# A change to a kernel

A Trainium2 kernel in Tile. Each change is traced through the code before it is run; then its result is given, and at the end why.

## The inputs

From the reference program:

~~~python
D_MODEL = 1024
BATCH = 1
SEQ = 512
DEPTH = 1
N_META = 16
EPS = 1e-6
ATT_HEADS = 8
ATT_HEAD_DIM = 64
ATT_WIDTH = ATT_HEADS * ATT_HEAD_DIM
Q_BLOCK = 128
HGRN_HEADS = 8
HGRN_K = 128
HGRN_V = 128
HGRN_KEY_WIDTH = HGRN_HEADS * HGRN_K
HGRN_WIDTH = HGRN_HEADS * HGRN_V
HGRN_CHUNK = 64
N_GROUPS = 4
EXPERTS_PER_GROUP = 8
N_EXPERTS = N_GROUPS * EXPERTS_PER_GROUP
TOP_K = 2
EXPERT_FF = 512
MOE_BLOCK = 128
IN_SIZES = (ATT_WIDTH, ATT_WIDTH, ATT_WIDTH, ATT_HEADS, HGRN_KEY_WIDTH, HGRN_KEY_WIDTH, HGRN_WIDTH, HGRN_WIDTH, D_MODEL, D_MODEL)
IN_WIDTH = sum(IN_SIZES)
D_FF = 2816
FOURIER_GROUPS = 8
FOURIER_GROUP_DIM = 64
D_FOURIER = FOURIER_GROUPS * FOURIER_GROUP_DIM
D_SCONV = 512
SCONV_WIDTH = 3
DN_HEADS = 4
DN_HEAD_DIM = 128
D_DN = DN_HEADS * DN_HEAD_DIM
DN_CONV_WIDTH = 3
CHUNK = 64
N_BRANCH = 3
PROJ_SIZES = (D_FOURIER, 3 * D_SCONV, 3 * D_DN, D_DN, 2 * DN_HEADS, 2 * DN_HEADS, N_BRANCH * D_MODEL)
_drawn_inputs = setup_inputs
def setup_inputs(seed=0):
    out = dict(first_inputs(seed))
    for name, value in second_inputs(seed + 1).items():
        if name != "x":
            out[name + "_2"] = value
    return out
def setup_inputs(seed=0):
    import zlib
    import numpy as np
    out = dict(_drawn_inputs(seed))
    spreads = {}
    factors = {'hgrn_norm_w': 3.416, 'b_router_group': 6.093, 'b_router_expert': 4.662, 'dn_norm_2': 3.91}
    for name, (base, spread) in spreads.items():
        noise = np.random.default_rng([zlib.crc32(name.encode()), seed]).standard_normal(out[name].shape)
        drawn = base * np.exp(spread * noise) if base else spread * noise
        out[name] = jnp.asarray(drawn.astype(out[name].dtype))
    for name, factor in factors.items():
        out[name] = (out[name] * factor).astype(out[name].dtype)
    return out
~~~

## The kernel

This version passes the check below. Parts that the changes do not touch are left out, as marked.

~~~python
import numpy as np
from contextlib import ExitStack
from collections import deque
from itertools import chain
import concourse.bass as bass
import concourse.tile as tile
from concourse import mybir
F32 = mybir.dt.float32
F32R = mybir.dt.float32r
I32 = mybir.dt.int32
U8 = mybir.dt.uint8
BF = mybir.dt.bfloat16
AF = mybir.ActivationFunctionType
OP = mybir.AluOpType
AX = mybir.AxisListType
PSUM = bass.MemoryType.PSUM
P = 128
D = 1024
KT = D // P
NM = 16
S = 512
NT = S // P
T = NM + S
HT = T // 2
# ... lines 25 to 27 left out
NE = 32
# ... lines 29 to 49 left out
def fourier_tables():
    n = np.arange(HT)[None, :]
    tok = np.zeros((P, 2, 5, HT))
    for r in range(2):
        t = 2 * np.arange(HT)[:, None] + r
        a = 2.0 * np.pi * ((t * n) % T) / T
        for j, f in enumerate((np.cos(a), -np.sin(a))):
# ... lines 57 to 61 left out
    ch = np.zeros((P, 2, P))
    for j, f in enumerate((np.cos(a), np.sin(a))):
        for g in (0, 64):
            ch[g : g + 64, j, g : g + 64] = f / np.sqrt(T * 64.0)
    return tok.astype(np.float32), ch.astype(np.float32)
def shape_constants():
# ... lines 68 to 70 left out
    f = {
        "ident": (p == c),
        "ones": np.ones((P, P)),
# ... lines 74 to 91 left out
    for d in (f, fm, fd):
        off, cols, n = {}, [], 0
        for k, v in d.items():
            v = np.asarray(v, np.float32)
            off[k] = (n, v.shape[1])
            cols.append(v)
            n += v.shape[1]
        arrays.append(np.ascontiguousarray(np.concatenate(cols, 1)))
        offs.append(off)
    return arrays, offs
class Builder:
# ... lines 103 to 108 stand in the diff
            kw.setdefault("reuse_waits", "tile")
        return (es or self.es).enter_context(self.tc.tile_pool(name=name, bufs=bufs, **kw))
    def nm(self, s):
        self.uid += 1
        return f"{s}_{self.uid}"
    def t(self, pool, shape, dt=F32, tag=None, name=None):
        n = name or tag
        return pool.tile(list(shape), dt, tag=tag or name, name=self.nm(n))
    def dump(self, name, ap, view=None):
        if name in self.dbg:
            dst = self.dbg[name]
            self.nc.sync.dma_start(view(dst) if view else dst, ap)
# ... lines 121 to 123 left out
        self.C = {}
# ... lines 125 to 151 left out
    def constants(self, pool, j):
        src = self.io[f"consts{j}"]
        ct = self.t(pool, tuple(src.shape), name=f"consts{j}")
        self.nc.sync.dma_start(ct, src)
        for k, (a, w) in self.io["const_off"][j].items():
            self.C[k] = ct[:, a : a + w]
    def banks(self, g, x, s):
# ... lines 159 to 161 left out
        self.ps = self.pool("psum", 1, self.pes, space=PSUM)
    def ptile(self, tag, shape):
        return self.ps.tile(shape, F32, tag=tag, name=self.nm(tag), bufs=self.nb[tag])
# ... lines 165 to 168 left out
    def p1(self):
        return self.ptile("s", [P, 512])
    def ln_exp_table(self, after):
        nc = self.nc
        with self.tc.issue_after(after.ins):
# ... lines 174 to 183 left out
    def after(self, i, j):
        self.tc.add_manual_dep(
            i.ins, j.ins.name, mybir.DependencyInfo(mybir.DependencyClass.NoSync, mybir.DependencyReason.DATA), reason="table")
    def act(self, *args, **kw):
        i = self.nc.scalar.activation(*args, **kw)
        self.after(i, self.table)
        self.last_table_use = i
        return i
# ... lines 192 to 194 left out
    def slab(self, src, r0, kt, c0, ncol, pool=None, share=False):
        nc = self.nc
        wp = pool or self.wp
        def v(x):
            return x[:, : kt * ncol].rearrange("p (k c) -> p k c", k=kt)
        raw = v(wp.tile([P, self.WF], F32, tag="raw", name=self.nm("raw"), bufs=2 if pool else self.raws))
        hi = v(self.t(wp, (P, self.WF), F32R, tag="whi"))
        lo = v(self.t(wp, (P, self.WF), F32R, tag="wlo"))
        nc.sync.dma_start(raw, src[r0 : r0 + kt * P, c0 : c0 + ncol].rearrange("(k p) c -> p k c", p=P))
        self.parts = [], []
        step = max(1, 1024 // ncol)
        for a in range(0, kt, step):
            b = min(kt, a + step)
            self.parts[0].append(nc.scalar.copy(hi[:, a:b], raw[:, a:b]))
            lo_engine = nc.gpsimd if share and (a or share == 2) else nc.vector
            self.parts[1].append(lo_engine.tensor_tensor(lo[:, a:b], raw[:, a:b], hi[:, a:b].bitcast(F32), OP.subtract))
        return hi, lo
    def mm3(self, outs, w, kt, c0, m, x, slices):
        self.run(self.mm3_steps(outs, w, kt, c0, m, x, slices))
    @staticmethod
    def run(steps):
        for _ in steps:
            pass
    def mm3_steps(self, outs, w, kt, c0, m, x, slices, step=2):
        nc = self.nc
        wh, wl = w
        xh, xl = x
        for k in range(kt):
            if k and k % step == 0:
# ... lines 224 to 230 stand in the diff
    def split(self, hi, lo, src):
        self.nc.scalar.copy(hi, src)
        self.nc.vector.tensor_tensor(lo, src, hi.bitcast(F32), OP.subtract)
    def gemm(self, src, r0, kt, c0, ncols, x, full, evac, slabw=256, big=False):
        slabw = min(slabw, self.WF // kt)
        for s0 in range(0, ncols, slabw):
            wd = min(slabw, ncols - s0)
            w = self.slab(src, r0, kt, c0 + s0, wd)
            for m in range(0, wd, P):
                self.tile_mm(w, kt, m, x, full, lambda ap: evac((s0 + m) // P, ap), big)
    def slabs(self, src, r0, kt, c0, ncols):
        wd = min(ncols, self.WF // kt // P * P)
        nxt = self.slab(src, r0, kt, c0, wd)
        for s0 in range(0, ncols, wd):
            w = nxt
            for m in range(0, wd, P):
                if m + P == wd and s0 + wd < ncols:
                    nxt = self.slab(src, r0, kt, c0 + s0 + wd, wd)
                yield w, m, (s0 + m) // P
    def tile_mm(self, w, kt, m, x, full, evac, big=False):
        self.run(self.tile_steps(w, kt, m, x, full, evac, big))
    def tile_steps(self, w, kt, m, x, full, evac, big=False):
        if full:
            p = self.pg()
            yield from self.mm3_steps([p[:, 0, :HT], p[:, 1, :HT]], w, kt, m, P, x, [(0, HT), (HT, T)])
            evac(p[:, :, :HT])
        else:
            p = self.pg()[:, 0] if big else self.p1()
            n = x[0].shape[-1]
            yield from self.mm3_steps([p[:, :]], w, kt, m, P, x, [(n - S, n)])
            evac(p[:, :])
# ... lines 262 to 265 left out
    def block1(self, mix_es, h2es):
        nc, tc, io = self.nc, self.tc, self.io
        with ExitStack() as es:
# ... lines 269 to 276 left out
            with ExitStack() as e2:
                tp = self.pool("b1n", 2, e2)
                xt = tp.tile([P, KT, T], F32, tag="xt", name="xt", bufs=1)
                def load(j):
                    (a, b), = self.cols(T, j)
# ... lines 282 to 285 left out
                tiles = self.slabs(io["w_in"], 0, KT, 2568, 1024)
                tiles = chain([next(tiles)], tiles)
# ... lines 288 to 292 left out
            with ExitStack() as e2:
                self.mixers(e2, es, tiles)
# ... lines 295 to 299 left out
    def norm_split(self, tp, h, wcol, x, half):
        nc = self.nc
        (a, b), = self.cols(T, half)
        t = lambda tag: self.t(tp, (P, b - a), tag=tag)
        ss = t("ss")
        nc.scalar.activation(ss, h[:, 0, a:b], AF.Square)
        for k in range(1, KT):
            sq = t("sq")
            nc.scalar.activation(sq, h[:, k, a:b], AF.Square)
# ... lines 309 to 311 left out
        nc.tensor.matmul(p, self.C["ones"], ss, start=True, stop=False)
        nc.tensor.matmul(p, self.C["ones"], sq, start=False, stop=True)
        r = t("r")
        self.act(r, p, AF.Ln, scale=1.0 / D, bias=self.eps)
        self.act(r, r, AF.Exp, scale=-0.5)
# ... lines 317 to 321 left out
    def interleave(a, b, ratio):
        end = object()
        acc = 0.0
        while next(a, end) is not end:
# ... lines 326 to 330 left out
    def mixers(self, es, oes, tiles):
        nc, io, u = self.nc, self.io, self.u
# ... lines 333 to 339 left out
        two_ = [(next(tiles), self.pg()) for _ in range(2)]
        for j, cs in enumerate(self.cols(T)):
# ... lines 342 to 345 left out
        for w, c, m in tiles:
# ... lines 347 to 350 left out
        self.filled, self.hg, self.at, self.late = set(), {}, {}, None
# ... lines 352 to 354 left out
        some = lambda n: [self.gate_item(*g) for _, g in zip(range(n), gates)]
# ... lines 356 to 364 left out
        def hgrn():
            for j in range(4):
                need(("h", j))
                yield from self.hgrn_pair(hw, 2 * j, *self.hg[j])
                self.heads = 2 * j + 2
        def att():
            for j in range(4):
                while ("a", j) not in self.filled:
                    yield
                yield from self.att_pair(self.aw, j, *self.at[j])
# ... lines 375 to 378 left out
        while cores:
            for c in list(cores):
                if next(c, end) is end:
# ... lines 382 to 395 left out
    def filler(self, items):
        items = list(items)
        def load():
            for i, (f, src, key, ok) in enumerate(items):
                if ok():
                    items.pop(i)
                    return f, key, self.slab(*src)
        nxt = load()
        while nxt:
            f, key, w = nxt
            nxt = load()
            yield from f(w)
# ... lines 408 to 412 left out
    def gate_item(self, n, m):
        nc = self.nc
        def ev(p):
# ... lines 416 to 420 left out
            self.act(e, e, AF.Exp, scale=-1.0)
            self.act(e, e, AF.Ln, bias=1.0)
            nc.gpsimd.tensor_tensor(x, x, e, OP.subtract)
            def end():
                i = self.act(x, x, AF.Exp)
# ... lines 426 to 428 left out
        return lambda w: self.tile_steps(w, KT, 0, self.u, False, ev, True), self.w_tile((4616, 5640, 6664)[n] + m * P), ("g", n, m), lambda: True
    def flush(self, after=None):
        end, self.late = self.late, None
        if end:
            i = end()
            if after:
                self.after(i, after)
    def att_items(self, j):
# ... lines 437 to 439 left out
        def tile(shape, tag, full, ev):
            def f(w):
                x = self.t(self.aw, shape, tag=tag)
                st.append(x)
                return self.tile_steps(w, KT, 0, self.u, full, lambda p: ev(x, p), not full)
            return f
        return [
            (tile((P, S), "qa", False, lambda x, p: nc.scalar.mul(x, p, 0.125)), self.w_tile(j * P), None, ok),
            (tile((P, T), "ka", True, lambda x, p: nc.scalar.copy(self.two(x), p)), self.w_tile(512 + j * P), None, ok),
            (tile((P, 5, P), "va", True, lambda x, p: self.to_token_major(self.hq, p, x, 0)), self.w_tile(1024 + j * P), ("a", j), ok),
        ]
    def hgrn_items(self, hq, j):
# ... lines 452 to 454 left out
        for kind, c0 in ((0, 1544), (1, 3592)):
            for m in (0, 1):
                def f(w, kind=kind, m=m):
                    if m == 0:
                        st.append(self.t(hq, (P, 2, S), tag="q") if kind == 0 else self.t(hq, (P, 5, 256), tag="vt"))
                    x = st[-1]
                    if kind == 0:
                        ev = lambda p: nc.scalar.mul(x[:, m], p, float(np.float32(128 ** -0.5)))
                    else:
                        ev = lambda p: self.to_token_major(hq, p, x, m)
                    return self.tile_steps(w, KT, 0, self.u, kind == 1, ev, kind == 0)
                items.append((f, self.w_tile(c0 + 256 * j + m * P), ("h", j) if kind and m else None, lambda: self.heads >= 2 * j - 2))
        return items
    def att_setup(self, ap_, es):
        nc, io, C, V = self.nc, self.io, self.C, self.V
# ... lines 470 to 505 left out
    def att_out(self, xp):
# ... lines 507 to 514 left out
        for w, c, m in self.slabs(self.io["w_attn_out"], 0, 4, 0, D):
# ... lines 516 to 518 left out
            def ev(p):
# ... lines 520 to 538 left out
        nc, C, cd, ct = self.nc, self.C, self.cd, self.ct
# ... lines 540 to 611 left out
        nc, C, V = self.nc, self.C, self.V
# ... lines 613 to 719 left out
            nc.tensor.matmul(pn[:, :], C["ones"], sq, start=True, stop=True)
# ... lines 721 to 724 left out
    def block1_out(self, es):
        nc, io = self.nc, self.io
# ... lines 727 to 729 left out
        for w, c, m in self.slabs(io["w_hgrn_out"], 0, KT, 0, D):
# ... lines 731 to 734 left out
            def ev(p):
# ... lines 736 to 738 left out
            if m == KT - 1:
                first = self.slab(io["w_o"], 0, 1, 0, D)
# ... lines 741 to 744 left out
        raw = self.t(self.mr, (P, 2, D), tag="raw")
# ... lines 746 to 748 left out
        hi = self.mw.tile([P, D], F32R, tag="whi", name=self.nm("whi"), bufs=HL)
# ... lines 750 to 758 left out
        return self.t(pool, (P, 2, D), tag="raw")
# ... lines 760 to 779 left out
    def proj_residual(self, first):
        nc, io, h2 = self.nc, self.io, self.h2
# ... lines 782 to 786 left out
        def slab(k):
            if not k:
                return [a[:, 0] for a in first]
            if not raws:
                raws.extend(self.raw_slabs(io["w_o"][k * P : min(k + 2, KT) * P]))
            return self.split_slab(raws.pop(0))
# ... lines 793 to 816 left out
    def pow_rstd(self, dst, ss, scale=1.0 / D):
# ... lines 818 to 832 left out
    def route(self, rp):
        nc, io, C, V = self.nc, self.io, self.C, self.V
# ... lines 835 to 852 left out
        T, Lg, Lt, ca, cb, sq, fac, hi, lo, cl, st = ([] for _ in range(11))
# ... lines 854 to 896 left out
        add = self.adds
# ... lines 898 to 938 left out
        last = tt(keyg, key0.rearrange("p a b -> p (a b)").unsqueeze(1).to_broadcast([P, 8, 2 * NT]),
# ... lines 940 to 960 left out
        for n, src in enumerate((key0, gates)):
# ... lines 962 to 981 left out
        nc, C = self.nc, self.C
# ... lines 983 to 1012 left out
    def experts(self, es, early, routing):
        nc, io, C = self.nc, self.io, self.C
        self.mr3 = self.pool("moer3", RAWS3, es, side="right")
        xp = self.pool("ex", 2, es, side="right")
        self.nraw, self.held, self.wants, self.pe = 0, {}, deque(), None
# ... lines 1018 to 1070 left out
        for pr in range(NE // 2):
            last = pr == NE // 2 - 1
            ph = self.pg()
            def first(a, b):
# ... lines 1075 to 1094 left out
            with self.in_order():
                first(KT - 2, KT)
            if pr % 2:
                sx = sxn if not last else None
# ... lines 1099 to 1108 left out
            nc.scalar.activation(hs, hv[0], AF.Silu)
            nc.vector.tensor_tensor(hs, hs, hv[1], OP.mult)
            with self.in_order():
                for _ in range(3):
# ... lines 1113 to 1123 left out
        for c in range(2):
# ... lines 1125 to 1127 left out
            y.append(gated(py, gs))
        self.run(self.scatter([(os_, y)]))
        self.banks(2, 0, 4)
    def overflow(self):
        nc, tc, io, C = self.nc, self.tc, self.io, self.C
        tt, ts, stt = nc.vector.tensor_tensor, nc.vector.tensor_scalar, nc.vector.scalar_tensor_tensor
        count = nc.values_load(self.maxcount[0:1, 0:1], min_val=0, max_val=S)
        a, b, w, y = (x[:, r] for x in [self.raw_tile() for _ in range(2)] for r in range(2))
# ... lines 1136 to 1141 left out
        with tc.If(count > CAP):
# ... lines 1143 to 1148 left out
            with tc.For_i(CAP, count, CAP):
# ... lines 1150 to 1154 left out
                with tc.For_i(0, NE, 1) as e:
                    ts(kb, kr, base, None, OP.subtract)
# ... lines 1157 to 1177 left out
                    nc.scalar.activation(hu, ph[:ROWS, 0], AF.Silu)
# ... lines 1179 to 1198 left out
    def enter(self, xt, tp, rs, split):
        nc, h2 = self.nc, self.h2
        ss = self.t(tp, (P, 2, NT), name="css")
        for j in range(0, NT, 2):
            col = lambda a, n, i: a[:, n, i : i + 1]
            sq = lambda x, n, i: nc.scalar.activation(tp.tile([P, D], BF, tag="sq", name=self.nm("sq"), bufs=1), x, AF.Square, accum_out=col(ss, n, i))
            for i in range(j, j + 2):
                q = sq(h2[:, i], 0, i)
                if i == 0:
                    for x in split[0][0]:
                        self.after(q, x)
            for i in range(j, j + 2):
                m = nc.vector.tensor_tensor(xt[:, i], h2[:, i], self.nrow[:, 0], OP.mult)
                if j:
                    self.after(m, last)
# ... lines 1214 to 1218 left out
            for i in range(j, j + 2):
                last = nc.vector.scalar_tensor_tensor(h2[:, i], xt[:, i], col(rs, 1, i), self.nrow[:, 1], OP.mult, OP.mult)
            if j == 0:
                for x in split[1][0]:
                    self.after(x, q)
                yield
            for x in split[1][1][j // 2 : j // 2 + 1]:
                self.after(x, r)
        self.pow_rstd(rs[:, 0], ss[:, 0])
    def meta2(self):
# ... lines 1229 to 1236 left out
        for k in range(KT):
            nc.tensor.matmul(p[:, :NM], self.C["ones"], x[:, k], start=k == 0, stop=k == KT - 1)
# ... lines 1239 to 1244 left out
    def to_features(self, src, i, put):
        pt = self.pg()
        for k in range(KT):
            self.nc.tensor.transpose(pt[:, k // 4, (k % 4) * P : (k % 4 + 1) * P], src[:, k * P : (k + 1) * P], self.C["ident"])
        for a in range(2):
            put(4 * a, pt[:, a].rearrange("p (k t) -> p k t", k=4))
    def enter_steps(self, h, x, xt, rs):
# ... lines 1252 to 1257 left out
        for i in range(NT):
            nc.scalar.mul(xt[:, i], xt[:, i], rs[:, 0, i : i + 1])
            self.to_features(xt[:, i], i, lambda k, p: nc.scalar.copy(h[:, k : k + 4, c(i)], p))
# ... lines 1261 to 1300 left out
    def block2(self):
        nc, V, io = self.nc, self.V, self.io
# ... lines 1303 to 1305 left out
        with ExitStack() as es:
# ... lines 1307 to 1309 left out
            self.u2 = x
# ... lines 1311 to 1320 left out
                next(enter)
                nc.sync.dma_start(h[:, :, :NM], io["m2T"].rearrange("(k p) t -> p k t", p=P))
                self.split(x[0][:, :, :NM], x[1][:, :, :NM], self.meta)
                pre = self.enter_steps(h, x, xt, rs)
                next(pre)
                self.run(enter)
            hp = self.pool("ffh", 1, fes)
# ... lines 1328 to 1334 stand in the diff
            self.weave(gemm, [(3, step(ch[0])), (9, uf(0)), (14, step(ch[0])), (15, uf(1))])
            fes.close()
            def leave():
                self.dump("hb1", h, fm)
                res.close()
                hes.close()
                ses.close()
                self.release_h2()
                self.h = self.merged = self.t(self.pool("b2r", 1, es, side="right"), (P, KT, S), name="hres")
            gemm, acc = self.mixer2(res, ses, ch[1], first, leave)
            xp = self.pool("b2z", 1, es)
            x3 = (self.t(xp, (P, KT, S), F32R, name="x3h"), self.t(xp, (P, KT, S), F32R, name="x3l"))
# ... lines 1347 to 1354 stand in the diff
            self.weave(gemm, [(3, step(ch[0]))])
            self.run(ch[1])
            ses.close()
            res.close()
    def cols(self, n, half=None):
        if half is not None:
            return [(half * n // 2, (half + 1) * n // 2)]
        return [(0, HT), (HT, T)] if n == T else [(0, S)]
    def prod(self, w, kt, m, x, n, half, evac):
        cs = self.cols(n, half)
        if len(cs) == 2:
            p = self.pg()
            o = [p[:, 0, :HT], p[:, 1, :HT]]
            v = p[:, :, :HT]
            view = self.two
        else:
            (a, b), = cs
            v = (self.p1() if half is not None else self.pg()[:, 0])[:, : b - a]
            o = [v]
# ... lines 1374 to 1379 stand in the diff
        n = 0
        for _ in steps:
            n += 1
            while calls and calls[0][0] <= n:
                calls.pop(0)[1]()
        for _, f in calls:
            f()
    def norm_pool(self, es):
        self.np = self.pool("nrm", 2, es, side="right")
        self.sumsq, self.lastsq = [None, None], [None, None]
    def square_sum(self, y, n, k, half):
        nc = self.nc
        for j in range(2) if half is None else (half,):
            (a, b), = self.cols(n, j)
            if k == 0:
                self.sumsq[j] = self.t(self.np, (P, b - a), tag="s")
                nc.scalar.activation(self.sumsq[j], y[:, a:b], AF.Square)
            else:
                sq = self.t(self.np, (P, b - a), tag="q" if k < KT - 1 else "l")
                nc.scalar.activation(sq, y[:, a:b], AF.Square)
                if k < KT - 1:
                    nc.gpsimd.tensor_tensor(self.sumsq[j], self.sumsq[j], sq, OP.add)
                else:
                    self.lastsq[j] = sq
    def norm_chain(self, h, ys, n, half, gout, gin, x, then):
        nc = self.nc
# ... lines 1406 to 1450 stand in the diff
            self.first.append(self.slab(wi, 0, KT, c, 256, share=2))
            parts.append(self.parts)
        self.first_split = parts
    def ffn(self, es, n, x, H, acc, wi, wo, pre):
        nc = self.nc
        tp = self.pool("fft", 2, es)
        def finish(i, sa, su, view, half):
            a, b = self.cols(n, half)[0][0], self.cols(n, half)[-1][1]
            nc.vector.tensor_tensor(view(sa), view(sa), su, OP.mult)
            self.split(H[0][:, i, a:b], H[1][:, i, a:b], sa[:, a:b])
        def unit(i, w, half=None, ahead=None):
            if half is None:
                for m in (0, 1):
                    sa = self.t(tp, (P, n), tag="sa")
                    def ev(p, view):
                        self.last_fn = nc.scalar.activation(view(sa), p, AF.Silu)
                    yield from self.prod(w[1], KT, m * P, x, n, half, ev)
                    if m and ahead:
                        ahead()
# ... lines 1470 to 1486 stand in the diff
        for part, nf in enumerate(parts):
            end = part == len(parts) - 1
            gate = None
            for s0 in range(0, nf, 2):
                c0 = (f0 + s0) * P
                nxt = []
                if part or s0:
                    gate = gate or self.slab(wi, 0, KT, c0, 256)
                    w = (self.slab(wi, 0, KT, self.FF + c0, 256), gate)
                    ahead = lambda: nxt.append(self.slab(wi, 0, KT, c0 + 256, 256) if s0 + 2 < nf else self.slab(wo, f0 * P, nf, 0, 256))
                    self.run(unit(s0, w, ahead=ahead))
# ... lines 1498 to 1500 left out
            def tile(w, k, half=None):
                def ev(p, view):
                    a = acc[:, k]
                    if part == 0:
                        nc.scalar.copy(view(a), p)
                    else:
                        nc.vector.tensor_tensor(view(a), view(a), p, OP.add)
                    if end:
                        self.square_sum(a, n, k, half)
                return self.prod(w, nf, k % 2 * P, H, n, half, ev)
            ws = []
            nxt = gate
            for k in range(0, KT, 2):
# ... lines 1514 to 1518 left out
                if k + 2 < KT:
                    nxt = self.slab(wo, f0 * P, nf, (k + 2) * P, 256)
# ... lines 1521 to 1525 left out
        def rest():
            for w, k in ws:
                yield from tile(w, k, 1)
        return rest()
    def mixer2(self, res, ses, pre, first, leave):
        nc, io = self.nc, self.io
        fm = lambda d: d.rearrange("(k p) t -> p k t", p=P)
        m = [a[:, :, :S] for a in self.u2]
        with ExitStack() as es:
            y = self.delta_net(es, pre, first, leave)
# ... lines 1536 to 1544 left out
            def tile(w, k, half=None):
                def ev(p, view):
                    nc.scalar.copy(view(acc[:, k]), p)
                    self.square_sum(acc[:, k], S, k, half)
                return self.prod(w, KT, k % 2 * P, m, S, half, ev)
            ws = []
            for j in range(4):
                w = self.slab(io["w_out_2"], 0, KT, 256 * j, 256)
                for k in (2 * j, 2 * j + 1):
                    if j < 2:
                        self.run(tile(w, k))
                    else:
                        ws.append((w, k))
# ... lines 1558 to 1560 left out
        def rest():
            for w, k in ws:
                yield from tile(w, k, 1)
        return rest(), acc
    def last_branch(self, es, y, out):
        nc, io = self.nc, self.io
        tp = self.pool("brd", KT, es)
        ths = [self.t(tp, (P, S), tag="th") for _ in range(KT)]
        def tanh(m, p):
            self.last_fn = nc.scalar.activation(ths[m], p, AF.Tanh, scale=0.5)
        for w, c, m in self.slabs(io["w_in_2"], 0, KT, 4112 + 2 * D, D):
            self.tile_mm(w, KT, c, self.u2, False, lambda p: tanh(m, p), True)
        for w, c, m in self.slabs(io["w_dn_out_2"], 0, 4, 0, D):
            def ev(p):
# ... lines 1575 to 1578 left out
                nc.vector.scalar_tensor_tensor(out[1][:, m], t, 0.5, out[0][:, m].bitcast(F32), OP.mult, OP.subtract)
            self.tile_mm(w, 4, c, y, False, ev, True)
    def branch(self, es, name, kt, x, src, gate, first):
        nc, io = self.nc, self.io
        tp = self.pool("br" + name, 2, es)
        def tanh(j, p):
            self.last_fn = nc.scalar.activation(ths[j], p, AF.Tanh, scale=0.5)
        for s0 in range(0, D, 256):
            ths = {}
            for w, m, j in self.slabs(io["w_in_2"], 0, KT, 4112 + gate * D + s0, 256):
                ths[j] = self.t(tp, (P, S), tag="th")
                yield from self.tile_steps(w, KT, m, self.u2, False, lambda p: tanh(j, p), True)
            for w, m, j in self.slabs(io[src], 0, kt, s0, 256):
                d = self.merged[:, s0 // P + j]
                def ev(p):
                    if first:
                        nc.vector.scalar_tensor_tensor(d, ths[j], 1.0, p, OP.add, OP.mult)
                    else:
                        nc.vector.scalar_tensor_tensor(ths[j], ths[j], 1.0, p, OP.add, OP.mult)
                        nc.vector.tensor_tensor(d, d, ths[j], OP.add)
                yield from self.tile_steps(w, kt, m, x, False, ev, True)
    def fourier(self, pre, first, leave):
        nc, io, C = self.nc, self.io, self.C
        with ExitStack() as es:
            uf = self.t(self.pool("fou", 1, es), (P, 4, 2, HT), name="uf")
            def tile(j, half):
# ... lines 1605 to 1617 stand in the diff
            tp = self.pool("fot", 2, es)
            yf = (self.t(xp, (P, 4, S), F32R, name="yfh"), self.t(xp, (P, 4, S), F32R, name="yfl"))
            fch = self.t(xp, (P, 256), name="fch")
            nc.sync.dma_start(fch, io["fch"].rearrange("p a b -> p (a b)"))
            ft = self.t(xp, (P, 2, 5, HT), name="ft")
            nc.sync.dma_start(ft, io["ftok"])
            fh = self.t(xp, (P, 2, 5, HT), F32R, name="fth")
# ... lines 1625 to 1628 left out
            def channels(j):
# ... lines 1630 to 1632 left out
                for r in range(2):
                    p = self.p1()
                    for t in range(2):
                        nc.tensor.matmul(p[:, 256 * t : 256 * t + 256], uf[:, j, r, P * t : P * t + P], fch, start=True, stop=True)
                    for c in range(2):
                        nc.tensor.matmul(q[32 * c : 32 * c + 32, P * r : P * r + P], uf[:, j, r, HT - 32 :], fch[:, P * c : P * c + P], start=True, stop=True)
# ... lines 1639 to 1642 left out
            def tokens(j, ah, al):
                p = self.pg()
                for r in range(2):
                    for i in range(5):
                        n = P if i < 4 else 64
                        for l, w in ((ah, fh), (al, fh), (ah, fl)):
                            nc.tensor.matmul(p[:, r, :HT], l[:n, r, i], w[:n, r, i], start=i == 0 and l is ah and w is fh, stop=i == 4 and w is fl)
                    yield
                e = self.t(tp, (P, HT), tag="fe")
                nc.scalar.copy(e, p[:, 0, :HT])
                y = self.t(tp, (P, S), tag="fy")
                nc.vector.tensor_tensor(y[:, : HT - NM], e[:, NM:], p[:, 1, NM:HT], OP.add)
                nc.vector.tensor_tensor(y[:, HT - NM :], e, p[:, 1, :HT], OP.subtract)
                self.split(yf[0][:, j], yf[1][:, j], y)
            last = None
            for j in range(4):
                a = channels(j)
                yield
                if last:
                    yield from tokens(j - 1, *last)
                last = a
            yield from tokens(3, *last)
            self.dump("yf", yf[0].bitcast(F32), lambda d: d.rearrange("(k p) t -> p k t", p=P))
            yield from self.branch(es, "f", 4, yf, "w_fourier_2", 0, True)
# ... lines 1667 to 1671 left out
    def sconv(self):
        nc, io, V = self.nc, self.io, self.V
        two = self.two
        with ExitStack() as es:
            xp = self.pool("sc", 1, es)
            y = (self.t(xp, (P, 4, S), F32R, name="ysh"), self.t(xp, (P, 4, S), F32R, name="ysl"))
            with ExitStack() as e2:
                tp = self.pool("sct", 1, e2)
                for s0 in range(0, 512, 256):
                    cs = {}
                    for n, off in (("c", 1024), ("h", 1536), ("b", 512)):
                        for w, mo, m in self.slabs(io["w_in_2"], 0, KT, off + s0, 256):
                            j = s0 // P + m
                            if n == "c":
# ... lines 1686 to 1688 left out
                                yield from self.tile_steps(w, KT, mo, self.u2, True, lambda p: nc.scalar.copy(two(c[:, 1 : T + 1]), p))
                                cs[m] = c
                            elif n == "h":
                                ci = two(cs[m][:, 1 : T + 1])
                                yield from self.tile_steps(w, KT, mo, self.u2, True, lambda p: nc.vector.tensor_tensor(ci, ci, p, OP.mult))
                            else:
                                o = self.t(tp, (P, S), tag="co")
                                self.conv(o, cs[m], [V["sconv"][:, 4 * t + j : 4 * t + j + 1] for t in range(3)], NM, S)
                                yield from self.tile_steps(w, KT, mo, self.u2, False, lambda p: nc.vector.tensor_tensor(o, o, p, OP.mult), True)
                                self.split(y[0][:, j], y[1][:, j], o)
            self.dump("ysc", y[0].bitcast(F32), lambda d: d.rearrange("(k p) t -> p k t", p=P))
            yield from self.branch(es, "s", 4, y, "w_sconv_out_2", 1, False)
    def few_rows(self, pool, w, n, x):
        nc, C = self.nc, self.C
# ... lines 1703 to 1709 left out
        for k in range(KT):
            for i in range(2):
                for j, (a, b) in enumerate(self.cols(T)):
# ... lines 1713 to 1715 left out
        nc.scalar.copy(self.two(f), pf[: 2 * n, :, :HT])
# ... lines 1717 to 1726 left out
    def dn_scalars(self, kp, dp):
        nc, io, C, R = self.nc, self.io, self.C, self.R2
        with ExitStack() as e2:
            fp = self.pool("dnf", 1, e2, side="right")
            tk = yield from self.few_rows(fp, io["w_in_2"][:, 4096:4112], 16, self.u2)
# ... lines 1732 to 1739 left out
            self.act(az, az, AF.Exp, scale=-1.0)
            self.act(az, az, AF.Ln, bias=1.0)
            ea = self.t(fp, (P, 8), name="ea")
            self.act(ea, R["alog"], AF.Exp)
# ... lines 1744 to 1756 left out
            nc.tensor.matmul(pt2[:, 8:40], C["ones"], g[:, 1:], start=True, stop=True)
            nc.tensor.matmul(pt2[:, :8], C["ones"][:NM], g[:NM, 0], start=True, stop=True)
# ... lines 1759 to 1767 left out
            self.act(egc, gc, AF.Exp)
            nc.vector.tensor_scalar(egc, egc, -1.0, None, OP.mult)
            etot = self.t(kp, (P, 5, 8), name="etot")
            self.act(etot, tot, AF.Exp)
            ekd = self.t(kp, (P, 5, 8), name="ekd")
            nc.vector.tensor_tensor(ekd, tot, gc, OP.subtract)
            self.act(ekd, ekd, AF.Exp)
# ... lines 1775 to 1788 left out
    def delta_net(self, es, pre, first, leave):
        nc, io, C, V = self.nc, self.io, self.C, self.V
        two = self.two
        H = 4
# ... lines 1793 to 1801 left out
        f = self.fourier(pre, first, leave)
# ... lines 1803 to 1811 left out
        kt = self.t(kp, (P, 5, H * P), name="dkt")
        vt = self.t(kp, (P, 5, H * P), name="dvt")
        self.dnx = (q, k, kt, vt, oacc)
# ... lines 1815 to 1818 left out
        def sums(part, j):
            sq = self.t(tp, (P, T), tag="cv")
            nc.scalar.activation(sq, qk[part][:, j], AF.Square)
            def f():
                for a, b in self.cols(T):
                    pn = self.p1()
                    nc.tensor.matmul(pn[:, :HT], C["ones"], sq[:, a:b], start=True, stop=True)
                    nc.scalar.copy(rsum[:, j, a:b], pn[:, :HT])
            return f
        def l2(part, j):
# ... lines 1829 to 1831 left out
            self.act(r, r, AF.Exp, scale=-0.5)
            nc.vector.scalar_tensor_tensor(x, x, sc, r, OP.mult, OP.mult)
        def features():
            pend, last = [], None
            for part in (2, 1, 0):
                for w, mo, j in self.slabs(io["w_in_2"], 0, KT, 2048 + part * 512, 512):
# ... lines 1838 to 1840 left out
                    self.tile_mm(w, KT, mo, self.u2, True, lambda p: nc.scalar.copy(two(x[:, 1 : T + 1]), p))
# ... lines 1842 to 1844 left out
                    if part == 0:
                        if j == 0:
                            self.ln_exp_table(last)
                            for jj in range(H):
                                l2(1, jj)
                        pend.append(lambda j=j: self.dn_transpose(k[:, j], kt, j))
                    dst = qk[part][:, j] if part < 2 else self.t(tp, (P, T), tag="cv")
                    self.conv(dst, x, [V["dnconv"][:, 12 * t + 4 * part + j : 12 * t + 4 * part + j + 1] for t in range(3)], 0, T)
                    last = nc.scalar.activation(dst, dst, AF.Silu)
                    if part == 2:
                        pend.append(lambda dst=dst, j=j: self.dn_transpose(dst, vt, j))
# ... lines 1856 to 1876 left out
        with ExitStack() as e2:
# ... lines 1878 to 1881 left out
            for j in range(H):
                sqs.append(tp.tile([P, S], F32, tag="osq", name=self.nm("osq"), bufs=4))
# ... lines 1884 to 1888 left out
                    nc.tensor.matmul(pn[:, :], C["ones"], sqs[j], start=True, stop=True)
# ... lines 1890 to 1892 left out
            def ev(m, p):
# ... lines 1894 to 1903 left out
        nc, C = self.nc, self.C
# ... lines 1905 to 1910 left out
    def dn_core(self, es):
# ... lines 1912 to 1919 left out
        for i in range(NT):
            last = i == NT - 1
# ... lines 1922 to 1925 left out
    def dn_inverse(self, U, n, d):
        nc, C, w_ = self.nc, self.C, self.dw
        H = 4
# ... lines 1929 to 1987 left out
        py = v1(self.p1())
# ... lines 1989 to 1993 left out
    def dn_batch(self, c, d, last=False):
        nc, C, tc = self.nc, self.C, self.tc
        tt, stt = nc.vector.tensor_tensor, nc.vector.scalar_tensor_tensor
        q, k, kt, vt, oacc = self.dnx
        w_ = self.dw
        H = 4
# ... lines 2000 to 2119 left out
def build(nc, tc, io, dbg=None, stop=99):
# ... lines 2121 to 2137 left out
    arrays, io = {}, {"const_off": off}
# ... lines 2139 to 2141 left out
        io[name] = nc.dram_tensor(f"in_{name}_dram", a.shape, mybir.dt.from_np(a.dtype), kind="ExternalInput").ap()
# ... lines 2143 to 2147 left out
~~~

## The check

Each version is built for the chip and then run in the instruction-level simulator with its race detector on. The run must end, and the outputs must be finite and agree with the reference within bounds. A version can fail by a data race, a semaphore race, a deadlock, NaN or inf, wrong values, a read of memory that it has not written, or a refusal by the build. The simulator fills memory that was never written with NaN and refuses most reads of bytes that still belong to an earlier tile. Tile gives a tile its slot at its first write; tiles of one tag take their slots in the order in which the code first writes them, while other ready work may be reordered; a deadlock over slots is found when the kernel is built.

## Change 1, to the kernel above

~~~diff
--- before.py
+++ after.py
@@ -103,6 +103,7 @@
     def __init__(self, nc, tc, io, es, dbg=None):
         self.nc, self.tc, self.io, self.es, self.dbg = nc, tc, io, es, dbg or {}
         self.uid = 0
+        self.marks = {}
         self.last_act = None
     def pool(self, name, bufs, es=None, **kw):
         if kw.get("space") is not bass.MemoryType.DRAM:
@@ -224,7 +225,7 @@
                 yield
             for n, (ww, xx) in enumerate(((wh, xh), (wh, xl), (wl, xh))):
                 for o, (a, b) in zip(outs, slices):
-                    nc.tensor.matmul(
+                    self.marks[k] = nc.tensor.matmul(
                         o, ww[:, k, c0 : c0 + m], xx[:, k, a:b],
                         start=(k == 0 and n == 0), stop=(k == kt - 1 and n == 2),
                     )
@@ -1328,7 +1329,7 @@
             H = (self.t(hp, (P, 8, T), F32R, name="Hh"), self.t(hp, (P, 8, T), F32R, name="Hl"))
             gemm = self.ffn(fes, T, x, H, acc, io["ffn1_wi_2"], io["ffn1_wo_2"], pre)
             first = []
-            uf = lambda j: lambda: first.append(self.slab(io["w_in_2"], 0, KT, 256 * j, 256, share=True))
+            uf = lambda j: lambda: first.append(self.next_slab(io["w_in_2"], 256 * j, j))
             spill = lambda half, a, b: nc.sync.dma_start(fm(self.hd)[:, :, max(a - NM, 0) : b - NM], h[:, :, max(a, NM) : b])
             ch = [self.norm_chain(h, acc, T, j, gh[:, 8:16], g(2), x, spill) for j in range(2)]
             step = lambda c: lambda: next(c, None)
@@ -1347,8 +1348,8 @@
             h = self.h
             ch = [self.norm_chain(h, acc, S, j, g(3), g(4), x3, None) for j in range(2)]
             self.first = []
-            fw = lambda c: lambda: self.first.append(self.slab(io["ffn2_wi_2"], 0, KT, c, 256, share=True))
-            self.weave(gemm, [(3, step(ch[0])), (9, fw(self.FF)), (14, step(ch[0])), (15, fw(0))])
+            fw = lambda j: lambda: self.first.append(self.next_slab(io["ffn2_wi_2"], (self.FF, 0)[j], j))
+            self.weave(gemm, [(3, step(ch[0])), (9, fw(0)), (14, step(ch[0])), (15, fw(1))])
             gemm = self.ffn(es, S, x3, [a[:, :, :S] for a in x], acc, io["ffn2_wi_2"], io["ffn2_wo_2"], ch[1])
             self.dump("hb2", h, fm)
             ch = [self.norm_chain(h, acc, S, j, gh[:, 40:48], None, None, None) for j in range(2)]
@@ -1374,6 +1375,18 @@
             view = lambda y: y[:, a:b]
         yield from self.mm3_steps(o, w, kt, m, P, x, cs)
         evac(v, view)
+        yield
+    def prods(self, w, kt, ms, x, n, half, evacs):
+        (a, b), = self.cols(n, half)
+        ps = [self.p1()[:, : b - a] for _ in ms]
+        for k in range(kt):
+            if k and k % 2 == 0:
+                yield
+            for m, p in zip(ms, ps):
+                for e, (ww, xx) in enumerate(((w[0], x[0]), (w[0], x[1]), (w[1], x[0]))):
+                    self.marks[k] = self.nc.tensor.matmul(p, ww[:, k, m : m + P], xx[:, k, a:b], start=k == 0 and e == 0, stop=k == kt - 1 and e == 2)
+        for p, evac in zip(ps, evacs):
+            evac(p, lambda y: y[:, a:b])
         yield
     @staticmethod
     def weave(steps, calls):
@@ -1406,45 +1419,57 @@
         (a, b), = self.cols(n, half)
         w = b - a
         t = lambda tag: self.np.tile([P, w], F32, tag=tag, name=self.nm(tag), bufs=1 if len(tag) > 1 else 2)
-        def rstd(parts):
-            p = self.p1()
-            for i, q in enumerate(parts):
-                nc.tensor.matmul(p[:, :w], self.C["ones"], q, start=i == 0, stop=i == len(parts) - 1)
+        def total(p, parts, first, last):
+            i = [nc.tensor.matmul(p[:, :w], self.C["ones"], q, start=first and q is parts[0], stop=last and q is parts[-1]) for q in parts]
+            return i[0]
+        def rstd(p):
             r = t("r")
             self.act(r, p[:, :w], AF.Ln, scale=1.0 / D, bias=self.eps)
-            self.act(r, r, AF.Exp, scale=-0.5)
+            self.rstd_end = self.act(r, r, AF.Exp, scale=-0.5)
             return r
         s = self.sumsq[half]
-        r = rstd([s, self.lastsq[half]])
-        parts = [s]
+        p = self.p1()
+        total(p, [s, self.lastsq[half]], True, True)
+        r = rstd(p)
+        parts = []
         for k in range(KT):
             y = t("y")
             hk = h[:, k, a:b]
             nc.vector.scalar_tensor_tensor(y, ys[:, k, a:b], gout[:, k : k + 1], r, OP.mult, OP.mult)
-            nc.vector.tensor_tensor(hk, hk, y, OP.add)
+            self.sums_end = nc.vector.tensor_tensor(hk, hk, y, OP.add)
             if x is None:
                 nc.sync.dma_start(self.io["outT"][k * P : (k + 1) * P, a:b], hk)
-            elif k == 0:
-                nc.scalar.activation(s, hk, AF.Square)
             else:
-                q = t("q" if k < KT // 2 else f"q{k}")
+                q = t(f"q{k}") if k else s
                 nc.scalar.activation(q, hk, AF.Square)
-                if k < KT // 2:
-                    nc.gpsimd.tensor_tensor(s, s, q, OP.add)
-                else:
-                    parts.append(q)
+                parts.append(q)
         if then:
             then(half, a, b)
         if x is None:
             return
         yield
-        r = rstd(parts)
+        p = self.p1()
+        self.groups = [total(p, parts[i:j], i == 0, j == KT) for i, j in ((0, 3), (3, 6), (6, KT))]
+        r = rstd(p)
         for k in range(KT):
             y = t("y")
             nc.vector.scalar_tensor_tensor(y, h[:, k, a:b], gin[:, k : k + 1], r, OP.mult, OP.mult)
-            nc.scalar.copy(x[0][:, k, a:b], y)
-            (nc.gpsimd if k % 2 else nc.vector).tensor_tensor(x[1][:, k, a:b], y, x[0][:, k, a:b].bitcast(F32), OP.subtract)
+            c = nc.scalar.copy(x[0][:, k, a:b], y)
+            i = nc.vector.tensor_tensor(x[1][:, k, a:b], y, x[0][:, k, a:b].bitcast(F32), OP.subtract)
+            if k == KT - 3:
+                self.copies_end, self.parts_end = c, i
     FF = 2816
+    def among(self, *ks):
+        for i, k in zip(self.groups, ks):
+            self.after(i, self.marks[k])
+    def next_slab(self, src, c, j):
+        w = self.slab(src, 0, KT, c, 256)
+        for x in self.parts[1]:
+            self.after(x, self.parts_end if j else self.sums_end)
+        for x in self.parts[0]:
+            if j:
+                self.after(x, self.copies_end)
+        return w
     def ffn_first(self, wi):
         self.first, parts = [], []
         for c in (self.FF, 0):
@@ -1470,17 +1495,24 @@
                     yield from self.prod(w[0], KT, m * P, x, n, half, lambda p, view: finish(i + m, sa, p, view, half))
             else:
                 su = [self.t(tp, (P, n), tag="su") for _ in range(2)]
-                for m in (0, 1):
-                    yield from self.prod(w[0], KT, m * P, x, n, half, lambda p, view: nc.scalar.copy(view(su[m]), p))
+                if n == S:
+                    yield from self.prods(w[0], KT, (0, P), x, n, half, [lambda p, view, m=m: nc.scalar.copy(view(su[m]), p) for m in (0, 1)])
+                else:
+                    for m in (0, 1):
+                        yield from self.prod(w[0], KT, m * P, x, n, half, lambda p, view: nc.scalar.copy(view(su[m]), p))
                 for m in (0, 1):
                     sa = self.t(tp, (P, n), tag="sa")
                     def ev(p, view):
-                        nc.scalar.activation(view(sa), p, AF.Silu)
+                        fn = nc.scalar.activation(view(sa), p, AF.Silu)
+                        if n == S and half == 0:
+                            self.after(fn, self.copies_end)
                         finish(i + m, sa, view(su[m]), view, half)
                     yield from self.prod(w[1], KT, m * P, x, n, half, ev)
         step = lambda: next(pre, None)
         step()
-        self.weave(unit(0, self.first, 0), [(12, step)])
+        self.weave(unit(0, self.first, 0), [(4 if n == S else 12, step)])
+        if n == S:
+            self.among(1, 3, 5)
         self.weave(unit(0, self.first, 1), [(4 * i, step) for i in range(1, 5)])
         f0 = 0
         parts = (8, 6, 8)
@@ -1605,13 +1637,14 @@
                 (a, b), = self.cols(T, half)
                 def ev(p, view):
                     nc.scalar.copy(uf[:, j, :, a // 2 : b // 2].rearrange("p r t -> p t r"), p.rearrange("p (t r) -> p t r", r=2))
-                return self.prod(first[j // 2], KT, j % 2 * P, self.u2, T, half, ev)
+                return ev
             def tiles(half):
-                for j in range(4):
-                    yield from tile(j, half)
+                for j in (0, 2):
+                    yield from self.prods(first[j // 2], KT, (0, P), self.u2, T, half, [tile(j, half), tile(j + 1, half)])
             step = lambda: next(pre, None)
             step()
-            self.weave(tiles(0), [(8, step)])
+            self.weave(tiles(0), [(4, step)])
+            self.among(4, 5, 6)
             self.run(tiles(1))
             leave()
             xp = self.pool("fo", 1, es)
~~~

### Trace

1. Hunks in order.
 - `__init__`: adds the dict `self.marks`.
 - `mm3_steps`: stores the latest matmul of each `k` in `marks[k]`.
 - `block2`, first site: `uf` now calls `next_slab` on `w_in_2`, tags "raw", "whi", "wlo", with no GpSimd share.
 - `block2`, second site: `fw` does the same for `ffn2_wi_2`, with columns `(self.FF, 0)[j]`.
 - `prods`: new; two PSUM tiles of tag "s", matmuls interleaved by `k`.
 - `norm_chain`: new tags q1 to q3, eight squares kept in `parts`, statistics matmuls in three groups, `sums_end`, `copies_end`, `parts_end`, and GpSimd dropped from the split.
 - `among` and `next_slab`: new manual edges.
 - `ffn.unit`: `prods` for the up half when `n == S`, an edge on Silu, the step moved from 12 to 4, and `among(1, 3, 5)`.
 - `fourier`: `prods` for the tiles, the step moved from 8 to 4, and `among(4, 5, 6)`.

2. `prods` indices. In `fourier`, `cols(T, half)` gives one range of 264 columns. That is 1056 bytes per partition, inside one 2 KiB bank. In `ffn` the range is 256 columns. `ms` is `(0, P)` on a 256-wide slab, so `ww[:, k, m : m + P]` ends at 256. Each tile starts its group with `start=k == 0 and e == 0` and stops at k=7, e=2. The two open groups lie in two PSUM tiles. The Trainium skill's PSUM page says `first_mm` clears bits over one bank, and two live tiles do not share a bank, so interleaving leaves both sums intact.

3. Evacuation closures. `fourier` passes `[tile(j, half), tile(j + 1, half)]`. Each call binds its own `j` and returns `ev(p, view)`, and the slabs are `first[0]` and `first[1]`. In `ffn` the lambda binds `m=m`, and `view(su[m])` slices `a:b` of a `[P, S]` tile. Both match what `prods` passes.

4. Statistics groups. `parts` is `[s, q1..q7]` with KT = 8. The slices are 0:3, 3:6 and 6:8, which is eight squares. `start` is true only for `s` in the first group and `stop` only for q7. Reuse of `s` as the k=0 square is a write after the first `total` read it, which Tile tracks. The tags q1 to q7 have one buffer each. Chain 0 reads them in its second step at 14, and chain 1 writes them in its first step inside `fourier` or `ffn`, so the code order is legal. q1 to q3 add 3 × 1056 = 3168 bytes at most; the limit cannot be formed from the printed lines.

5. When `x is None` (last norm), `parts` stays empty and the function returns before the second `p1()`. `copies_end` is not needed there. Closed by `if x is None: return`.

6. `next_slab` edges. `after(i, j)` places `i` behind `j`, as `self.after(i, self.table)` shows. For slab 0, called at 9, `sums_end` was set by the step at 3. For slab 1, called at 15, `copies_end` and `parts_end` were set at 14. Hi copies and `copies_end` are on ScalarE; lo subtracts and `parts_end` are on VectorE. All targets are earlier in code and none needs the new slab, so no cycle arises.

7. Silu edge. `self.after(fn, self.copies_end)` runs in `ev` of the gate tiles at half 0. Does `copies_end` belong to chain 1 by then? `prods` yields at k=2, 4, 6 and at its end, so n=4 is reached before the gate tiles, and the weave calls `step` there. `copies_end` is chain 1's. The Silu therefore waits for the statistics of chain 1, which makes the position of those statistics matter.

8. `among` in `ffn`. The order of first writes of tag "s" in the code for `unit(0, self.first, 0)`:
 - yields 1 to 4: `prods` writes su0 and su1;
 - at n=4: `step` runs `p = self.p1()` and writes it with `groups[0]`, the matmul of `ones` on `s`;
 - yields 5 to 8: `prod(w[1], ..., 0)` writes gate tile 0. With `half` 0, `self.p1() if half is not None` picks tag "s";
 - yields 9 to 12: gate tile 1, tag "s" again, overwrites `marks[0..7]`.
 After the weave, `self.among(1, 3, 5)` puts `groups[0]` behind `marks[1]`, the last k=1 matmul of gate tile 1. Can that be met?

9. Trace of the order. `marks[1]` writes the same PSUM tile as gate tile 1's k=0 matmul with `start`, so it follows that tile's first write. Tiles of one tag are first written in code order, so gate tile 1's first write follows gate tile 0's, which follows the first write of the statistics tile. That first write is `groups[0]` itself. The chain is `groups[0]` → `marks[1]` → gate tile 1 k=0 → gate tile 0 k=0 → `groups[0]`. Free banks do not break it, since the order of first writes binds and not the number of slots.

10. `among` in `fourier`, met earlier in the kernel. `tiles(0)` takes `prods` for j=0, four yields, then `(4, step)` runs chain 1's second part: `p = self.p1()`, first written by `groups[0]`. Then `prods` for j=2 takes two more "s" tiles and resets `marks`. `self.among(4, 5, 6)` puts `groups[0]` behind the last k=4 matmul of the second pair. That matmul follows the k=0 matmul of its tile, a first write of tag "s" coming after the statistics tile's in code. The same cycle closes.

11. Could the edge be harmless because it points at a later instruction? `enter` already uses such forward edges (`self.after(x, q)` for split copies traced before `q`), so they do take part in scheduling. `groups[1]` and `groups[2]` are not first writes and would be satisfiable alone; only `groups[0]` closes the loop. Before the change no edge ran from a statistics matmul to a later tile.

12. Weighing. Arithmetic, shapes and PSUM accumulation hold. Growth of the norm pool is small but not totalled. The first fault is the `among(4, 5, 6)` edge in `fourier`, followed by `among(1, 3, 5)` in `ffn`. Both are independent of timing, given that first writes of one tag keep code order. The forecast is a deadlock found when the kernel is built.

Verdict before the run: it deadlocks (chance of passing: 24 in 100).

### Result

The version deadlocked.

~~~text
DeadlockException: Deadlock detected!
Tile whi_1953_13836 (needed by I-13839, InstTensorCopy from kernel.py::209) is waiting for a slot of tag 'whi' of pool 'w1024' (bufs=2); all of that tag's slots are held by whi_1943_13770, whi_1946_13776.
Tile raw_1967_13935 (needed by I-13938, InstDMACopy from kernel.py::204) is waiting for a slot of tag 'raw' of pool 'w1024' (bufs=3); all of that tag's slots are held by raw_1952_13835, raw_1957_13869, raw_1960_13875.
If the tiles on a line above must be live at the same time, raise bufs= for their tag or give some of them another tag.
  line 2177, in kernel: with tile.TileContext(nc) as tc:
~~~

## Trying a fix

Step 10 found it, step 9 its twin. The message shows the backlog: `whi_1953` behind `whi_1943` and `whi_1946`, `raw_1967` behind three raws, likely `branch` slabs whose matmuls await `u2`. Statistics must be coded after their marked tile's first write, at both sites.

~~~diff
--- before.py
+++ after.py
@@ -1511,7 +1511,5 @@
         step = lambda: next(pre, None)
         step()
-        self.weave(unit(0, self.first, 0), [(4 if n == S else 12, step)])
-        if n == S:
-            self.among(1, 3, 5)
+        self.weave(unit(0, self.first, 0), [(5, step), (8, lambda: self.among(1, 3, 5))] if n == S else [(12, step)])
         self.weave(unit(0, self.first, 1), [(4 * i, step) for i in range(1, 5)])
         f0 = 0
@@ -1644,5 +1642,5 @@
             step = lambda: next(pre, None)
             step()
-            self.weave(tiles(0), [(4, step)])
+            self.weave(tiles(0), [(5, step)])
             self.among(4, 5, 6)
             self.run(tiles(1))
~~~

At yield 5 the second pair, or gate tile 0, has written k=0 and k=1, so the statistics tile comes later in tag order. Calling `among` at 8 takes gate tile 0's marks before gate tile 1 overwrites them. Gate tile 0 now stays in PSUM until the Silu edge clears, beside the statistics tile; two slots suffice. The `s` count and ScalarE table order rest on unprinted lines, and the deadlock may have hidden a later fault. Chance of passing: 80 in 100.

The patched version passed the check.

The pass confirms that coding the statistics after the marked tile's first write breaks the cycle; the patched version was not run on a chip. "must be coded after" is too strong: a separate PSUM tag would also remove the order between first writes. The patch cures the fault. In `ffn` the statistics now stand among gate tile 0's matmuls, not gate tile 1's. That hunk was not run alone; "likely `branch` slabs" rests partly on left-out lines.

## Why change 1 failed

The rule comes from the check's text: tiles of one tag are first written in code order. An edge that holds such a first write behind a matmul into a same-tag tile that is first written later in the code therefore closes a cycle, however many slots are free. Before the change the statistics matmuls in `rstd` had no manual edge to a later matmul, so code order alone could be met.

On a chip. The build stops while the instructions are being ordered, so no program exists and nothing reaches a chip.

The trace in hindsight. Step 10 decided it. The second fault, steps 8 and 9, lies in the `ffn` lines; the message does not show it separately, and it was not run alone. The patched version does not have it: at 5 yields gate tile 0 already holds its k=0 and k=1 matmuls, and `among` at 8 still reads that tile's marks. The result also supports step 11's reading that forward edges bind, while the space doubt in step 4 is answered by the patched version, which keeps those tags.

To carry over. When a manual edge puts a tile's first write behind another instruction, check that this instruction does not depend on a same-tag tile first written later in the code. Count the yields to see on which side of that first write the call lands.
